# A change to a kernel

A Trainium2 kernel in raw Bass. Each change is traced through the code before it is run; then its result is given, and at the end why.

## The inputs

From the reference program:

~~~python
D_MODEL = 2048
BATCH = 1
SEQ = 256
DEPTH = 1
ATTN_HEAD_DIM = 64
D_ATTN = D_MODEL // 2
N_ATTN_HEADS = D_ATTN // ATTN_HEAD_DIM
ROT_DIM = ATTN_HEAD_DIM // 4
ROPE_THETA = 500000.0
DILATED_PATTERNS = ((128, 1), (512, 4), (2048, 16))
ATTN_BLOCK = 128
SSM_HEAD_DIM = 64
D_SSM = D_MODEL // 2
N_SSM_HEADS = D_SSM // SSM_HEAD_DIM
SSM_GROUPS = 4
SSM_STATE = 128
CONV_WIDTH = 4
SSD_CHUNK = 128
D_CONV = D_SSM + 2 * SSM_GROUPS * SSM_STATE
DT_MIN = 1e-3
DT_MAX = 1e-1
D_MIX = D_ATTN + D_SSM
D_IN = 3 * D_ATTN + D_SSM + D_CONV + N_SSM_HEADS
N_MEM = 256
N_CROSS_HEADS = 4
CROSS_HEAD_DIM = 128
D_CROSS = N_CROSS_HEADS * CROSS_HEAD_DIM
D_FF = 4 * D_MODEL
EPS = 1e-6
PLE_DIM = 256
RMS_EPS = 1e-6
N_HEADS = 16
QK_NOPE_DIM = 128
QK_ROPE_DIM = 64
V_HEAD_DIM = 128
QK_HEAD_DIM = QK_NOPE_DIM + QK_ROPE_DIM
Q_LORA_RANK = 768
KV_LORA_RANK = 512
ROPE_THETA_2 = 10000.0
Q_BLOCK = 128
D_RNN = D_MODEL
RNN_BLOCKS = 16
RNN_BLOCK_DIM = D_RNN // RNN_BLOCKS
LRU_C = 8.0
def setup_inputs(seed=0):
    out = dict(first_inputs(seed))
    for name, value in second_inputs(seed + 1).items():
        if name != "x":
            out[name + "_2"] = value
    return out
def setup_inputs(seed=0):
    import zlib
    import numpy as np
    out = dict(_drawn_inputs(seed))
    spreads = {}
    factors = {'g_q': 4.307,
     'g_k': 3.848,
     'g_attn_out': 3.756,
     'conv_b': 3.072,
     'g_ssm_out': 4.007,
     'g_cross': 8.0,
     'g_mem': 8.0,
     'g_cq': 8.0,
     'g_ck': 8.0,
     'g_mlp': 2.855,
     'b_gate_2': 62.296,
     'q_norm_2': 8.0,
     'kv_norm_2': 5.996,
     'conv_b_2': 41.584,
     'b_rg_a_2': 200.0,
     'b_rg_x_2': 64.0,
     'ple_norm_2': 200.0,
     'w_rg_a_2': 64.0,
     'w_rg_x_2': 7.306,
     'lru_lambda_2': 60.336,
     'ffn_norm_2': 8.0,
     'w_peer_q_2': 4.476,
     'peer_subkeys_2': 4.473,
     'peer_u_2': 4.93,
     'peer_v_2': 4.438,
     'p_2': 6.385,
     'w_ple_gate_2': 8.0,
     'w_ple_proj_2': 6.396}
    for name, (base, spread) in spreads.items():
        noise = np.random.default_rng([zlib.crc32(name.encode()), seed]).standard_normal(out[name].shape)
        drawn = base * np.exp(spread * noise) if base else spread * noise
        out[name] = jnp.asarray(drawn.astype(out[name].dtype))
    for name, factor in factors.items():
        out[name] = (out[name] * factor).astype(out[name].dtype)
    return out
~~~

## The kernel

This version passes the check below. Parts that the changes do not touch are left out, as marked.

~~~python
from contextlib import ExitStack
import numpy as np
import concourse.bass as bass
from concourse import mybir
F32 = mybir.dt.float32
U32 = mybir.dt.uint32
I32 = mybir.dt.int32
R32 = mybir.dt.float32r
ALU = mybir.AluOpType
ACT = mybir.ActivationFunctionType
AXX = mybir.AxisListType.X
NEG = -1e30
EPS = 1e-6
T = 256
# ... lines 15 to 35 left out
class Queue:
    def __init__(self, sem, chain):
        self.sem, self.chain, self.n, self.ops, self.seen = sem, chain, 0, [], {}
    def wait(self, toks):
        for t in toks:
# ... lines 41 to 46 left out
            if self.seen.get(key, 0) < v:
                self.seen[key] = v
                self.ops.append((0, sem, v))
# ... lines 50 to 57 left out
    def tok(self):
        return (self.sem, self.n, id(self))
# ... lines 60 to 70 left out
class Slot:
    def __init__(self, ap, sem):
        self.ap, self.sem, self.n, self.free = ap, sem, 0, None
        SLOTS.append(self)
    def fill(self, q, fn, *toks):
        q.wait([self.free, *toks])
        self.n += 16
        q.ops.append((2, fn, self.sem))
# ... lines 79 to 81 left out
        self.ap, self.free = ap, None
class Ring:
    def __init__(self, items):
        self.items, self.at = items, 0
    def next(self):
        self.at += 1
        return self.items[(self.at - 1) % len(self.items)]
def step(g):
    if g is not None:
        try:
            next(g)
        except StopIteration:
            pass
def drain(g):
    for _ in g:
        pass
def pipeline(gens):
    live = []
    gens = list(gens)
    while gens or live:
        if gens:
            live.append(gens.pop(0))
        for g in list(live):
            try:
                next(g)
            except StopIteration:
                live.remove(g)
        yield
def twice(g):
    for _ in g:
        step(g)
        yield
def build(nc, A, out):
    ctx = ExitStack()
    with ctx:
# ... lines 117 to 122 left out
        X = sb("X", [128, 16, T])
# ... lines 124 to 134 left out
        TMP = sb("TMP", [128, 2, 1024])
        RS = sb("RS", [128, 2, T])
        SM = sb("SM", [128, 512])
        GT = sb("GT", [128, T])
        KEEP = sb("KEEP", [128, 4, T])
        RX, CX = KEEP[:, 2, :], KEEP[:, 3, :]
        PS = [ctx.enter_context(nc.psum_tensor(f"ps{i}", [128, 512], F32)) for i in range(8)]
        def con(name):
            o, n = co[name]
            return CON[:, o:o + n]
        def vec(name, i=0, n=1):
            o = vo[name][0] + i
            return VEC[:, o:o + n]
        PE = Queue(sem("s_pe"), False)
        V = Queue(sem("s_v"), True)
        S = Queue(sem("s_a"), True)
# ... lines 151 to 155 left out
        norm_bank = Bank(PS[3][:, :])
        score_banks = Ring([Bank(PS[4][:, :]), Bank(PS[5][:, :])])
        tr_bank = Bank(PS[6][:, :])
        out_bank = Bank(PS[7][:, :])
        tmp_free = [None, None]
        tmp_at = [0]
        rs_free = [None, None]
        rs_at = [0]
        def big(o, n):
            return BIG[:, o:o + n]
        def chunks(o, n):
            return BIG[:, o:o + n * T].rearrange("p (c t) -> p c t", t=T)
        def mm(o, l, r, start, stop, *toks, inc=False):
            return PE(lambda e: e.matmul(o, l, r, start=start, stop=stop, skip_group_check=True), *toks, inc=inc)
# ... lines 170 to 172 left out
        def act(o, i, f, *toks, bias=0.0, scale=1.0, acc=None):
            if acc is not None:
                return S(lambda e: e.activation(o, i, f, bias=bias, scale=scale, accum_out=acc), *toks)
            return S(lambda e: e.activation(o, i, f, bias=bias, scale=scale), *toks)
# ... lines 177 to 182 left out
        def tt(o, a, b, op, *toks):
            return V(lambda e: e.tensor_tensor(o, a, b, op), *toks)
# ... lines 185 to 190 left out
        def load(dst, src, name, q=None):
            s = Slot(dst, sem(name))
# ... lines 193 to 195 left out
        XQ = [Slot(X[:, 4 * i:4 * i + 4, :], sem(f"s_x{i}")) for i in range(4)]
# ... lines 197 to 203 left out
        def split(src, hi, lo, toks, war=None):
# ... lines 205 to 248 left out
        def dense(n, K, cw, a, evac, bg=None, parts=1):
            c = 0
            for _ in range(n):
                if parts > 1:
                    assert cw == 128
                b = None
                for u in range(parts):
                    p, t = take(K * cw)
                    for j in range(cw // 128):
                        if u == 0:
                            b = dense_banks.next()
                        x, k0 = (a[u], 0) if isinstance(a, list) else (a, u * K)
                        for k in range(K):
                            last = products(b.ap[:, 0:T], p, k * cw + j * 128, x, k0 + k, u == 0 and k == 0,
                                            u == parts - 1 and k == K - 1, t, b.free, end=(k == K - 1))
                        p.free = last
                        if u == parts - 1:
                            b.free = evac(c, b.ap[:, 0:T], last)
                            c += 1
                    step(bg)
            return last
        def dense_tok(n, K, cw, a, evac, bg=None, parts=1):
            for c in range(n):
                bs = [dense_banks.next() for _ in range(2)]
                for u in range(parts):
                    p, t = take(K * cw)
                    for i, b in enumerate(bs):
                        o = b.ap[:, 0:cw]
                        for k in range(K):
# ... lines 278 to 282 left out
                            last = mm(o, xl, wh, False, end, inc=(k == K - 1))
# ... lines 284 to 288 left out
        class Squares:
            def __init__(self, nch):
                self.nch, self.n, self.todo = nch, 0, []
            def add(self, src, m, *toks):
                i = tmp_at[0] % 2
                tmp_at[0] += 1
                sq = TMP[:, i, 0:m * T].rearrange("p (c t) -> p c t", t=T)
                a = act(sq, src, ACT.Square, *toks, tmp_free[i])
                self.todo.append((i, sq, m, a))
            def flush(self):
                for i, sq, m, a in self.todo:
                    for k in range(m):
                        self.last = mm(norm_bank.ap[:, 0:T], con("ones"), sq[:, k, :], self.n == 0,
                                       self.n == self.nch - 1, a, norm_bank.free, inc=(k == m - 1))
                        self.n += 1
                    tmp_free[i] = self.last
                self.todo = []
        def tmp():
# ... lines 307 to 314 stand in the diff
            sq = Squares(nch)
            for c0 in range(0, nch, 4):
                m = min(4, nch - c0)
                sq.add(src[:, c0:c0 + m, :], m, toks if len(toks) < nch else toks[c0:c0 + m])
                yield
                sq.flush()
            return sq
        def rms_steps(src, nch, dst, gain, n, toks, war=None, sq=None, keep=None, d0=0, scale=None):
            R = scale
            if R is None:
                if sq is None:
                    sq = yield from sums(src, nch, toks)
                sq.flush()
# ... lines 328 to 334 stand in the diff
                if keep is None:
                    i, buf = tmp()
                else:
                    i, buf = None, keep[:, c0:c0 + m, :]
                for c in range(m):
                    t = stt(buf[:, c, :], src[:, c0 + c, :], gain(c0 + c), R, ALU.mult, ALU.mult, toks,
                            war if i is None else tmp_free[i])
                if scale is None:
                    rs_free[r] = t
                t = dst.cut(buf[:, 0:m, :], d0 + c0, m, t, war)
                if i is not None:
                    tmp_free[i] = t
                c0 += m
                yield
        def rms(*args, **kw):
            drain(rms_steps(*args, **kw))
            return V.tok()
        def head_rstd(src, nch, per, n, toks, dst):
# ... lines 353 to 358 stand in the diff
                sq = TMP[:, i, :].rearrange("p (c t) -> p c t", t=T)
# ... lines 360 to 382 stand in the diff
                                        self.a.hi[:, c, :].bitcast(F32), ALU.mult, ALU.subtract, hi, self.war)
# ... lines 384 to 391 stand in the diff
            return tt(o, ps, RX, ALU.mult, *toks)
        def columns(row, c0):
            for i in range(2):
                p = tr(tr_bank.ap[:, i * 128:i * 128 + 128], row[:, i * 128:i * 128 + 128], V.tok(), tr_bank.free,
                       inc=(i == 1))
            tr_bank.free = vcopy(SM[:, c0:c0 + 2], tr_bank.ap[:, 0:256:128], p)
            return tr_bank.free
        def residual(c, ps, tok):
            xt[c] = tt(X[:, c, :], X[:, c, :], ps, ALU.add, tok)
            xn[0].add(c, xt[c])
            return xt[c]
        def residual_only(c, ps, tok):
# ... lines 404 to 410 stand in the diff
                v = stt(P.ap, b.ap, scale, mask, ALU.mult, ALU.add, t, P.free)
                b.free = v
                V(lambda e: e.tensor_reduce(den[:, 0:2], P.ap.rearrange("p (a k) -> p a k", a=2), AXX, ALU.max,
                                            negate=True))
                m = V.tok()
                for i in range(2):
                    a = act(P.ap[:, i * T:i * T + T], P.ap[:, i * T:i * T + T], ACT.Exp, m,
                            bias=den[:, i:i + 1], acc=den[:, 2 + i:3 + i])
            else:
                V(lambda e: e.tensor_reduce(den[:, 0:2], b.ap.rearrange("p (a k) -> p a k", a=2), AXX, ALU.max,
                                            negate=True), t)
                m = ts(den[:, 0:2], den[:, 0:2], scale, None, ALU.mult, None)
                for i in range(2):
                    a = act(P.ap[:, i * T:i * T + T], b.ap[:, i * T:i * T + T], ACT.Exp, m, P.free,
                            bias=den[:, i:i + 1], scale=scale, acc=den[:, 2 + i:3 + i])
                b.free = a
            recip(den[:, 4:6], den[:, 2:4], a)
# ... lines 428 to 435 stand in the diff
                       v, tr_bank.free, inc=(n == len(blocks) - 1))
            P.free = t
            w = 128 * len(blocks)
            a = scopy(PT.ap[:, 0:w], tr_bank.ap[:, 0:w], t, PT.free)
            tr_bank.free = a
            yield
            lo, hi = o.base_partition() if callable(o.base_partition) else o.base_partition, o.shape[0]
            ob = out_bank.ap[lo:lo + hi, 0:T]
            mm(ob, vl(0), PT.ap[:, 0:T], True, False, a, out_bank.free, otok)
            if causal:
                t = mm(out_bank.ap[lo:lo + hi, 128:T], vl(1), PT.ap[:, T:T + 128], False, True, inc=True)
            else:
                t = mm(ob, vl(1), PT.ap[:, T:2 * T], False, True, inc=True)
            PT.free = t
            out_bank.free = scopy(o, ob, t)
            yield
        class Buf:
            def __init__(self, ap):
                self.ap, self.free = ap, None
# ... lines 455 to 464 left out
        VT = big(4096, 2048).rearrange("p (i d) -> p i d", i=2)
        Z = chunks(6144, 8)
        XBC = chunks(8192, 16)
# ... lines 468 to 500 left out
        dense(16, 8, 128, h1, evac_qk, g_an, parts=2)
        drain(g_an)
        qkr = [None] * 16
        def norm_rope():
# ... lines 505 to 507 left out
            for c in range(16):
                b = score_banks.next()
                for j in range(2):
                    t = mm(b.ap[64 * j:64 * j + 64, 0:T], con("ident")[0:32, 2 * c + j:2 * c + j + 1].to_broadcast([32, 64]),
                           rb, True, True, t_r, b.free, inc=(j == 1))
                t = stt(QK[:, c, :], QK[:, c, :], vec("g_q" if c < 8 else "g_k"), b.ap[:, 0:T], ALU.mult, ALU.mult, t)
# ... lines 514 to 516 left out
                yield
                b = score_banks.next()
                p = mm(b.ap[:, 0:T], con("rot1"), QK[:, c, :], True, True, t, b.free, inc=True)
                rt = TMP[:, 1, 0:T]
                t = tt(rt, b.ap[:, 0:T], CS1[:, 1, :], ALU.mult, p, t_cs[0], tmp_free[1])
                b.free = t
                tt(QK[:, c, :], QK[:, c, :], CS1[:, 0, :], ALU.mult, p)
                qkr[c] = tt(QK[:, c, :], QK[:, c, :], rt, ALU.add)
                tmp_free[1] = qkr[c]
# ... lines 526 to 532 stand in the diff
            yield
        def before():
            yield from norm_rope()
            yield from mem_sums()
        g_nr = before()
        t_v = [None]
        def evac_v(i, c0, n, ps, tok):
# ... lines 540 to 546 stand in the diff
            c, lo = h // 2, 64 * (h % 2)
            q, k = QK[lo:lo + 64, c, :], QK[lo:lo + 64, 8 + c, :]
            def score(b, free):
                for i in range(2):
                    t = mm(b[:, i * T:i * T + T], q[:, i * 128:i * 128 + 128], k, True, True,
# ... lines 552 to 559 stand in the diff
        def evac_dt(c, ps, tok):
            t = tt(DT, ps[0:16, :], RX[0:16, :], ALU.mult, tok)
            t_dt[0] = ts(DT, DT, vec("dt_bias")[0:16, :], None, ALU.add, None)
            return t
        dense(1, 8, 128, h1, evac_dt, g_nr, parts=2)
        t_zs = [None] * 8
        t_xbc = [None] * 16
        CK = chunks(2048, 4)
        CV = big(3072, 1024).rearrange("p (i d) -> p i d", i=2)
        def log1p_exp(x, m, y, z, p, tok):
            ts(m, x, 0.0, None, ALU.max, None, tok)
            ts(y, x, -1.0, None, ALU.mult, None)
            t = tt(y, x, y, ALU.min)
            t = act(y, y, ACT.Exp, t)
            ts(z, y, 2.0, None, ALU.add, None, t)
            recip(z, z)
            tt(y, y, z, ALU.mult)
            tt(z, y, y, ALU.mult)
            ts(p, z, 1.0 / 17, None, ALU.mult, None)
            for d in (15, 13, 11, 9, 7, 5, 3):
                stt(p, p, 1.0 / d, z, ALU.add, ALU.mult)
            stt(p, p, 1.0, y, ALU.add, ALU.mult)
            return stt(x, p, 2.0, m, ALU.mult, ALU.add)
        DA = SM[0:16, 0:T]
        ACS = KEEP[0:16, 1, :]
        ACT_ = SM[:, 320:352].rearrange("p (i h) -> p i h", i=2)
        DTT = SM[:, 352:384].rearrange("p (i h) -> p i h", i=2)
        SSB = 14848
        CB = big(SSB, 256).rearrange("p (i l) -> p i l", i=2)
        EE = [big(SSB + 256 + 256 * i, 256) for i in range(2)]
        WW = [Buf(big(SSB + 768 + 256 * i, 256)) for i in range(2)]
        ECS = [Buf(big(SSB + 1280 + 128 * i, 128)) for i in range(2)]
        XW = Buf(SM[:, 384:448])
        PV = Buf(SM[:, 448:512])
        sst = [None] * 8
        def ssd_pre():
            xx = [TMP[0:16, i, j * T:j * T + T] for i in range(2) for j in range(2)]
            V.wait([tmp_free[0], tmp_free[1]])
            t = log1p_exp(DT, *xx, t_dt[0])
            tmp_free[0] = tmp_free[1] = t
            yield
            yield
            al = SM[0:16, 288:289]
            a = act(al, vec("a_log")[0:16, :], ACT.Exp, t)
            ts(DA, DT, al, -1.0, ALU.mult, ALU.mult, a)
            for i in range(2):
                V(lambda e, i=i: e.tensor_tensor_scan(ACS[:, i * 128:i * 128 + 128], con("ones")[0:16, :],
                                                      DA[:, i * 128:i * 128 + 128], 0.0, ALU.mult, ALU.add))
# ... lines 608 to 610 left out
            for src, dst in ((ACS, ACT_), (DT, DTT)):
                for i in range(2):
                    p = tr(tr_bank.ap[:, i * 16:i * 16 + 16], src[:, i * 128:i * 128 + 128], t, tr_bank.free,
                           inc=(i == 1))
# ... lines 615 to 626 left out
        def ssd_x(c0):
            while t_xbc[c0] is None or t_xbc[15] is None:
                yield
            yield
            for i in range(2):
                for c in range(c0, c0 + 4):
                    p = tr(tr_bank.ap[:, (c - c0) * 128:(c - c0) * 128 + 128], XBC[:, c, i * 128:i * 128 + 128],
                           t_xbc[c], tr_bank.free, inc=(c == c0 + 3))
                tr_bank.free = t_xst[0] = vcopy(XST[:, i, c0 * 128:c0 * 128 + 512], tr_bank.ap[:, :], p)
                yield
        t_acs, t_bt, t_xst = [None], [None], [None]
        cbt = [None]
        def ssd_head(h):
            g, c, lo = h // 4, h // 2, 64 * (h % 2)
            Bg, Cg = XBC[:, 8 + g, :], XBC[:, 12 + g, :]
            if h % 4 == 0:
                sb_ = score_banks.next()
                for i in range(2):
                    p = mm(sb_.ap[:, i * 128:i * 128 + 128], Bg[:, i * 128:i * 128 + 128],
                           Cg[:, i * 128:i * 128 + 128], True, True, sb_.free, t_xbc[8 + g], t_xbc[12 + g], inc=(i == 1))
                sb_.free = cbt[0] = tt(CB, sb_.ap[:, 0:T].rearrange("p (i l) -> p i l", i=2),
                                       con("triu").unsqueeze(1).to_broadcast([128, 2, 128]), ALU.mult, p)
            k = h % 2
            sb_ = score_banks.next()
            p = mm(sb_.ap[:, 0:T], con("ident")[0:16, h:h + 1].to_broadcast([16, 128]), ACS, True, True,
                   sb_.free, t_acs[0], inc=True)
            E_ = EE[k]
            for i in range(2):
                t = ts(E_[:, i * 128:i * 128 + 128], sb_.ap[:, i * 128:i * 128 + 128], ACT_[:, i, h:h + 1], 0.0,
                       ALU.subtract, ALU.min, p)
# ... lines 657 to 662 stand in the diff
                t = stt(WW[k].ap[:, i * 128:i * 128 + 128], E_[:, i * 128:i * 128 + 128], DTT[:, i, h:h + 1],
                        CB[:, i, :], ALU.mult, ALU.mult, WW[k].free)
            t = tt(ECS[k].ap, ECS[k].ap, Cg[:, 128:T], ALU.mult, t_xbc[12 + g])
            yield
            p = mm(tr_bank.ap[:, 0:64], BT[:, g * 128:g * 128 + 128], XW.ap, True, True, t_xw, t_bt[0], tr_bank.free, inc=True)
            XW.free = p
            a = scopy(PV.ap, tr_bank.ap[:, 0:64], p, PV.free)
            tr_bank.free = a
            yield
            ob = out_bank.ap[lo:lo + 64, 0:T]
            xs = XST[:, :, h * 64:h * 64 + 64]
            mm(ob[:, 0:128], xs[:, 0, :], WW[k].ap[:, 0:128], True, True, t, t_xst[0], out_bank.free)
            mm(ob[:, 128:T], xs[:, 1, :], WW[k].ap[:, 128:T], True, False)
            p = mm(ob[:, 128:T], PV.ap, ECS[k].ap, False, True, a, inc=True)
            WW[k].free = ECS[k].free = PV.free = p
            y = XBC[lo:lo + 64, c, :]
            t = stt(y, y, vec("d_skip", c)[lo:lo + 64, :], ob, ALU.mult, ALU.add, p)
            out_bank.free = t
            sst[c] = tt(Z[lo:lo + 64, c, :], Z[lo:lo + 64, c, :], y, ALU.mult, t_zs[c])
            yield
        def head_norm(src, toks, g):
            rb = SM[0:4, 0:T]
            t_r = head_rstd(src, 4, 1, 128, toks, rb)
            yield
            for c in range(4):
                b = score_banks.next()
                t = mm(b.ap[:, 0:T], con("ident")[0:4, c:c + 1].to_broadcast([4, 128]), rb, True, True, t_r, b.free,
                       inc=True)
                b.free = stt(src[:, c, :], src[:, c, :], vec(g), b.ap[:, 0:T], ALU.mult, ALU.mult, t)
                yield
        t_attn, t_memcut, ckt = [None], [None], [None] * 4
        mxa = Act(bigr(4096, 8), bigr(0, 8))
        mxs = Act(bigr(16384, 8), bigr(18432, 8))
        def mixers():
            yield from g_nr
            yield from ssd_pre()
            APT[0].free = [tmp_free[0], tmp_free[1]]
            yield from pipeline(attn(h) for h in range(16))
            tmp_free[1] = [tmp_free[1], APT[0].free]
            t_attn[0] = [PE.tok(), S.tok()]
# ... lines 703 to 721 stand in the diff
                                 [sst[2 * g + 1]], t_memcut, d0=2 * g)
        g_bg = mixers()
        def evac_z(c, ps, tok):
            t = scaled(Z[:, c, :], ps, tok)
            if c % 4 == 3:
                z = act(Z[:, c - 3:c + 1, :], Z[:, c - 3:c + 1, :], ACT.Silu, t)
                for j in range(c - 3, c + 1):
                    t_zs[j] = z
            return t
        dense(8, 8, 128, h1, evac_z, g_bg, parts=2)
        ctok = [None] * 16
        def conv(dst, ps, w, b, tok):
            t_ps = scaled(CX, ps, tok)
            t = ts(dst, CX, w(3), b, ALU.mult, ALU.add)
# ... lines 736 to 748 left out
        late = []
        for c in range(17):
            if c < 16:
                late.append(act(mh.hi[:, c, :], MEM[:, c, :], ACT.Identity, t_mem, t_hfree, scale=vec("g_mem", c)))
            if c:
                mh.tok[c - 1] = stt(mh.lo[:, c - 1, :], MEM[:, c - 1, :], vec("g_mem", c - 1),
                                    mh.hi[:, c - 1, :].bitcast(F32), ALU.mult, ALU.subtract, late[c - 1], t_hfree)
        t_memcut[0] = V.tok()
        assert t_attn[0] is not None
        def evac_ck(c, ps, tok):
            ckt[c] = tt(CK[:, c, :], ps, KEEP[:, 0, :], ALU.mult, tok, t_attn[0])
            return ckt[c]
        dense(4, 8, 128, mh, evac_ck, twice(g_bg), parts=2)
        t_cv = [None]
        def evac_cv(i, c0, n, ps, tok):
            t_cv[0] = act(CV[:, i, c0:c0 + n], ps, ACT.Identity, tok, t_rm[0], scale=SM[:, 291 + i:292 + i])
            return t_cv[0]
# ... lines 766 to 772 stand in the diff
        def evac_cq(c, ps, tok):
            cqt[0] = scaled(CQ[:, c, :], ps, tok)
            return cqt[0]
        t_hfree = dense(4, 8, 128, hc, evac_cq, parts=2)
        drain(head_norm(CQ, [cqt[0]], "g_cq"))
        t_cqn = V.tok()
        CP = [Buf(big(4096 + 512 * i, 512)) for i in range(3)]
        CPT = Buf(big(5632, 512))
        cot = [None] * 4
        def cross(h):
            def score(b, free):
                for i in range(2):
                    t = mm(b[:, i * T:i * T + T], CQ[:, h, i * 128:i * 128 + 128], CK[:, h, :], True, True,
                           t_cqn, t_ckn[0], free, inc=(i == 1))
                return t
            den = SM[:, 256 + 8 * (h % 4):264 + 8 * (h % 4)]
# ... lines 789 to 791 left out
        drain(pipeline(cross(h) for h in range(4)))
# ... lines 793 to 814 left out
        CKV, KR, C_Q = chunks(8192, 4), chunks(9216, 1), chunks(9472, 6)
# ... lines 816 to 821 left out
        MASK = Slot(con("mask"), sem("s_mask"))
# ... lines 823 to 829 left out
        c2t = {}
        LOW = BIG[:, 8192:8192 + 11 * T].rearrange("p (c t) -> p c t", t=T)
        def evac_low(c, ps, tok):
            c2t[c] = scaled(LOW[:, c, :], ps, tok, t_bfree)
            return c2t[c]
        dense(11, 8, 128, hn, evac_low, parts=2)
        xrt = [None] * 16
        ytk = [None] * 16
        def evac_xr(c, ps, tok):
            V.wait([t_bfree])
            t_ps, xrt[c] = conv(XR[:, c, :], ps, lambda j: vec("conv_w2", 4 * c + j), vec("conv_b2", c), tok)
            return t_ps
        RA = BIG[:, 17664:18688].rearrange("p (c t) -> p c t", t=T)
        RI = BIG[:, 18688:19712].rearrange("p (c t) -> p c t", t=T)
        RM = TMP[:, 0, :].rearrange("p (c t) -> p c t", t=T)
        def rglru():
            t_prev = None
# ... lines 847 to 852 stand in the diff
                    mm(bk.ap[:, 0:T], WRG[:, c * 128:c * 128 + 128], XR[:, c, :], True, True, t_rg, xrt[c], bk.free)
                    p = mm(bk.ap[:, T:2 * T], WRG[:, 2048 + c * 128:2048 + c * 128 + 128], XR[:, c, :], True, True,
                           inc=True)
                    a = act(RA[:, j, :], bk.ap[:, 0:T], ACT.Sigmoid, p, t_prev, bias=vec("b_a", c))
                    a = act(RI[:, j, :], bk.ap[:, T:2 * T], ACT.Sigmoid, p, bias=vec("b_x", c))
                    bk.free = a
                    t = ts(RA[:, j, :], RA[:, j, :], NSP[:, c:c + 1], None, ALU.mult, None, a)
                    yield
                t = tt(RI, RI, XR[:, c0:c0 + 4, :], ALU.mult)
                a = act(RM, RA, ACT.Tanh, t, tmp_free[0], scale=-1.0)
                a = act(RA, RA, ACT.Exp, t)
                yield
                sq = TMP[:, 1, :].rearrange("p (c t) -> p c t", t=T)
# ... lines 866 to 878 left out
        dense(16, 8, 128, hn, evac_xr, g_rg, parts=2)
# ... lines 880 to 890 left out
        dense(16, 8, 128, hn, evac_yr, g_rg, parts=2)
# ... lines 892 to 899 left out
        dense(16, 8, 128, hn, evac_gate(GR, 16), parts=2)
        t_hfree = dense(16, 8, 128, hn, evac_gate(GA_, 0), parts=2)
        ys = hs_act()
        for c in range(0, 16, 4):
            ys.cut(YR[:, c:c + 4, :], c, 4, ym[c], t_hfree)
        t_yfree = V.tok()
        def rope2(buf, tok):
            bk = score_banks.next()
            p = mm(bk.ap[:, 0:T], con("rot2"), buf, True, True, tok, bk.free, inc=True)
            rt = TMP[:, 1, 0:T]
            t = tt(rt, bk.ap[:, 0:T], CS1[:, 1, :], ALU.mult, p, tmp_free[1], t_trig)
            bk.free = t
            tt(buf, buf, CS1[:, 0, :], ALU.mult, p)
# ... lines 913 to 928 stand in the diff
        V2 = [HF[:, 1, 2048:4096], big(4096, 2048)]
        qt2 = {}
        qpt = [None] * 8
        def evac_uq(c, ps, tok):
            if c < 16:
                qt2[c] = scopy(QN[:, c, :], ps, tok, xo[0])
                return qt2[c]
            qt2[c] = scopy(QP[:, c - 16, :], ps, tok, t_yo)
            return qt2[c]
        t_uq = dense(24, 6, 128, cqs, evac_uq)
# ... lines 939 to 946 left out
        def evac_v2(i, c0, n, ps, tok):
            v2t[0] = scopy(V2[i][:, c0:c0 + n], ps, tok, t_yo, t_uq)
            return v2t[0]
        dense_tok(8, 4, 256, cks, evac_v2)
        MP = [Buf(big(6144, 512)), Buf(big(6656, 512)), Buf(big(7168, 512))]
        t_ckfree = PE.tok()
        MPT = Buf(TMP[:, 0, 0:384])
        mot = [None] * 16
        def mla(h):
            lo = 64 * (h % 2)
            def score(b, free):
                for i in range(2):
# ... lines 959 to 965 stand in the diff
                V.wait([t_mask])
            if h == 0:
                MPT.free = tmp_free[0]
            den = SM[:, 256 + 8 * (h % 4):264 + 8 * (h % 4)]
            yield from softmax_head(MP[h % 3], MPT, den, score, 192.0 ** -0.5, con("mask"), True,
                                    lambda kt: V2[kt][:, h * 128:h * 128 + 128], QN[:, h, :], v2t[0])
            mot[h] = S.tok()
        g_ml = pipeline(mla(h) for h in range(16))
        drain(g_ml)
        tmp_free[0] = MPT.free
# ... lines 976 to 986 left out
        dense(16, 8, 128, os_, evac_ao, parts=2)
        xn[0] = Normed("ffn_norm", PE.tok())
        dense(16, 8, 128, mix, residual, parts=2)
# ... lines 990 to 1006 left out
        gs = Ring([Slot(big(12288 + 2048 * i, 2048), sem(f"s_r{i}")) for i in range(4)])
        def scoring():
# ... lines 1009 to 1022 left out
            for g in range(4):
                while pqt[4 * g + 3] is None:
                    yield
                for i in range(2):
                    bk = score_banks.next()
# ... lines 1028 to 1053 left out
        def route(i, h):
            while sct[i][h // 2] is None:
                yield
            V.wait([sct[i][h // 2], tmp_free[0]])
# ... lines 1058 to 1090 left out
        late = [False]
        def values(i, h, t):
            g, d, den = part(i, h)
            stt(g, g, den[:, 1:2], d, ALU.mult, ALU.mult, t)
            for k in range(16 * h, 16 * h + 16):
                s, t = gather(A["peer_v"], i, k)
                if k == 0:
                    t = ts(ACC[:, i, :], s.ap, GA[:, i, 0:1], None, ALU.mult, None, t, t_hfree)
                else:
                    t = stt(ACC[:, i, :], s.ap, GA[:, i, k:k + 1], ACC[:, i, :], ALU.mult, ALU.add, t)
                s.free = acct[i] = t
                yield
        def part(i, h):
            n = 384 + 2 * (8 * i + h)
            return GA[:, i, 16 * h:16 * h + 16], DOT[:, i, 16 * h:16 * h + 16], SM[:, n:n + 2]
        def experts():
            work = [(i, h) for h in range(8) for i in range(2)]
            routes, ready = chain(work), []
            for i, h in work:
                while ext[i][h] is None:
                    if sct[i][h // 2] is None:
                        yield
                    else:
                        step(routes)
                g, d, den = part(i, h)
# ... lines 1116 to 1127 stand in the diff
            for head in ready:
                yield from values(*head)
        def chain(work):
            for i, h in work:
                yield from route(i, h)
        g_sc, g_ex = scoring(), experts()
        def beside():
            while True:
                step(g_sc)
                step(g_ex)
                yield
        t_hfree = dense(16, 8, 128, hp, evac_pq, beside(), parts=2)
        drain(g_sc)
        t_pqfree = [PE.tok(), S.tok()]
        late[0] = True
# ... lines 1143 to 1152 left out
        for n, _ in enumerate(g_ex):
# ... lines 1154 to 1156 left out
        for c0 in range(0, 16, 2):
            bk = score_banks.next()
# ... lines 1159 to 1174 left out
        sq = Squares(16)
        dense(16, 8, 128, hg, evac_pg, parts=2)
# ... lines 1177 to 1191 left out
        def _(e):
            SP.play(e)
        @block.gpsimd
        def _(e):
            G.play(e)
        @block.scalar
        def _(e):
            S.play(e)
        @block.vector
        def _(e):
            V.play(e)
        @block.tensor
        def _(e):
# ... lines 1205 to 1243 left out
def kernel(**inp):
# ... lines 1245 to 1302 left out
    vec = {
# ... lines 1304 to 1325 left out
~~~

## The check

Each version is built for the chip and then run in the instruction-level simulator with its race detector on. The run must end, and the outputs must be finite and agree with the reference within bounds. A version can fail by a data race, a semaphore race, a deadlock, NaN or inf, wrong values, a read of memory that it has not written, or a refusal by the build. The simulator fills memory that was never written with NaN and refuses most reads of bytes that still belong to an earlier tile.

## Change 1, to the kernel above

~~~diff
--- before.py
+++ after.py
@@ -307,8 +307,8 @@
             i = tmp_at[0] % 2
             tmp_at[0] += 1
             return i, TMP[:, i, :].rearrange("p (c t) -> p c t", t=T)
-        def rstd(sq, dst, n, *war):
-            a = act(dst, norm_bank.ap[:, 0:T], ACT.Sqrt, sq.last, *war, bias=con("eps"), scale=1.0 / n)
+        def rstd(last, dst, n, *war):
+            a = act(dst, norm_bank.ap[:, 0:T], ACT.Sqrt, last, *war, bias=con("eps"), scale=1.0 / n)
             norm_bank.free = a
             recip(dst, dst, a)
         def sums(src, nch, toks):
@@ -328,7 +328,7 @@
                 r = rs_at[0] % 2
                 rs_at[0] += 1
                 R = RS[:, r, :]
-                rstd(sq, R, n, rs_free[r])
+                rstd(sq.last, R, n, rs_free[r])
             c0 = 0
             while c0 < nch:
                 m = min(1 if c0 == 0 else 3 if c0 == 1 else 4, nch - c0)
@@ -353,6 +353,7 @@
             rows = nch * per
             name, w = ("sel2", 30) if per == 2 else ("sel1", 3)
             sel = con(name)
+            bk = score_banks.next()
             for c0 in range(0, nch, 4):
                 i = tmp_at[0] % 2
                 tmp_at[0] += 1
@@ -360,23 +361,34 @@
                 a = act(sq, src[:, c0:c0 + 4, :], ACT.Square, toks, tmp_free[i])
                 for k in range(4):
                     c = c0 + k
-                    p = mm(norm_bank.ap[0:rows, 0:T], sel[:, w - per * c:w - per * c + rows], sq[:, k, :],
-                           c == 0, c == nch - 1, a, norm_bank.free, inc=(k == 3))
+                    p = mm(bk.ap[0:rows, 0:T], sel[:, w - per * c:w - per * c + rows], sq[:, k, :],
+                           c == 0, c == nch - 1, a, bk.free, inc=(k == 3))
                 tmp_free[i] = p
-            a = act(dst, norm_bank.ap[0:rows, 0:T], ACT.Sqrt, p, bias=con("eps")[0:rows, :], scale=1.0 / n)
-            norm_bank.free = a
+            a = act(dst, bk.ap[0:rows, 0:T], ACT.Sqrt, p, bias=con("eps")[0:rows, :], scale=1.0 / n)
+            bk.free = a
             return recip(dst, dst, a)
         class Normed:
             def __init__(self, gain, war, a=None):
                 self.a, self.gain, self.war = a or hs_act(), gain, war
-                self.sq, self.late = Squares(16), []
+                self.late, self.n, self.todo, self.free = [], 0, [], [list(tmp_free)] * 8
             def add(self, c, tok, m=1):
                 for j in range(c, c + m):
                     hi = act(self.a.hi[:, j, :], X[:, j, :], ACT.Identity, tok, self.war, scale=vec(self.gain, j))
                     self.low()
                     self.late.append((j, hi))
-                self.sq.flush()
-                self.sq.add(X[:, c:c + m, :], m, tok)
+                s = c % 8
+                sq = TMP[:, s // 4, s % 4 * T:(s % 4 + m) * T].rearrange("p (c t) -> p c t", t=T)
+                self.todo.append((s, sq, m, act(sq, X[:, c:c + m, :], ACT.Square, tok, self.free[s:s + m])))
+                if len(self.todo) > 2:
+                    self.flush()
+            def flush(self):
+                s, sq, m, a = self.todo.pop(0)
+                for k in range(m):
+                    self.n += 1
+                    self.last = mm(norm_bank.ap[:, 0:T], con("ones"), sq[:, k, :], self.n == 1, self.n == 16, a,
+                                   norm_bank.free, inc=(k == m - 1))
+                for k in range(s, s + m):
+                    self.free[k] = self.last
             def low(self):
                 for c, hi in self.late:
                     self.a.tok[c] = stt(self.a.lo[:, c, :], X[:, c, :], vec(self.gain, c),
@@ -384,8 +396,10 @@
                 self.late = []
             def done(self):
                 self.low()
-                self.sq.flush()
-                rstd(self.sq, RX, 2048, V.tok())
+                while self.todo:
+                    self.flush()
+                tmp_free[0] = tmp_free[1] = self.last
+                rstd(self.last, RX, 2048, V.tok())
                 return self.a
         xn = [None]
         def scaled(o, ps, *toks):
@@ -404,7 +418,7 @@
             xt[c] = tt(X[:, c, :], X[:, c, :], ps, ALU.add, tok)
             return xt[c]
         xt = [t_x[c // 4] for c in range(16)]
-        def softmax_head(P, PT, den, score, scale, mask, causal, vl, o, otok):
+        def softmax_head(P, PT, den, score, scale, mask, causal, vl, o, otok, ahead=2):
             b = score_banks.next()
             t = score(b.ap, b.free)
             if mask is not None:
@@ -428,8 +442,8 @@
             for i in range(2):
                 n = 128 if causal and i == 0 else T
                 v = ts(P.ap[:, i * T:i * T + n], P.ap[:, i * T:i * T + n], den[:, 4 + i:5 + i], None, ALU.mult, None)
-            yield
-            yield
+            for _ in range(ahead):
+                yield
             blocks = [(0, 0), (1, 0), (1, 1)] if causal else [(0, 0), (1, 0), (0, 1), (1, 1)]
             for n, (i, k) in enumerate(blocks):
                 t = tr(tr_bank.ap[:, n * 128:n * 128 + 128], P.ap[:, i * T + k * 128:i * T + k * 128 + 128],
@@ -526,7 +540,7 @@
                 yield
         def mem_sums():
             sq = yield from sums(MEM, 16, [t_mem])
-            rstd(sq, KEEP[:, 0, :], 2048)
+            rstd(sq.last, KEEP[:, 0, :], 2048)
             yield
             yield
             t_rm[0] = columns(KEEP[:, 0, :], 291)
@@ -540,7 +554,7 @@
             t_v[0] = act(VT[:, i, c0:c0 + n], ps, ACT.Identity, tok, t_rv[0], scale=SM[:, 289 + i:290 + i])
             return t_v[0]
         dense_tok(4, 4, 256, h1, evac_v, twice(g_nr), parts=4)
-        AP_ = [Buf(big(14848 + 512 * i, 512)) for i in range(3)]
+        AP_ = [Buf(big(o, 512)) for o in (12288, 14848, 15360, 15872)]
         APT = [Buf(TMP[:, 1, 512:896])]
         atok = [None] * 8
         def attn(h):
@@ -552,8 +566,8 @@
                            qkr[c], qkr[8 + c], free, inc=(i == 1))
                 return t
             den = SM[:, 256 + 8 * (h % 4):264 + 8 * (h % 4)]
-            yield from softmax_head(AP_[h % 3], APT[0], den, score, 1.0, con("mask"), True,
-                                    lambda kt: VT[:, kt, h * 64:h * 64 + 64], q, t_v[0])
+            yield from softmax_head(AP_[h % 4], APT[0], den, score, 1.0, con("mask"), True,
+                                    lambda kt: VT[:, kt, h * 64:h * 64 + 64], q, t_v[0], 3)
             atok[c] = S.tok()
         DT = GT[0:16, :]
         t_dt = [None]
@@ -657,6 +671,7 @@
             a = act(ECS[k].ap, sb_.ap[:, 128:T], ACT.Exp, t, ECS[k].free)
             sb_.free = a
             a = act(E_, E_, ACT.Exp, t)
+            yield
             t_xw = ts(XW.ap, XST[:, 0, h * 64:h * 64 + 64], E_[:, 127:128], DTT[:, 0, h:h + 1], ALU.mult, ALU.mult, a,
                       XW.free, t_xst[0])
             for i in range(2):
@@ -703,19 +718,13 @@
             yield from rms_steps(QT, 8, mxa, lambda c: vec("g_attn", c), 1024, t_attn, t_attn)
             yield from ssd_b()
             yield from ssd_x(0)
-            for g in range(4):
-                if g == 2:
-                    yield from ssd_x(4)
-                yield from pipeline(ssd_head(h) for h in range(4 * g, 4 * g + 4))
-                while t_memcut[0] is None:
-                    yield
-                if g:
-                    yield from ssm_norm(g - 1)
+            yield from pipeline(ssd_head(h) for h in range(8))
+            yield from ssd_x(4)
+            while t_memcut[0] is None:
+                yield
+            yield from pipeline([ssm_norm(0), *(ssd_head(h) for h in range(8, 12)), ssm_norm(1),
+                                 *(ssd_head(h) for h in range(12, 16)), ssm_norm(2)])
             yield from ssm_norm(3)
-            while ckt[3] is None:
-                yield
-            yield from head_norm(CK, ckt, "g_ck")
-            t_ckn[0] = V.tok()
         t_ckn = [None]
         def ssm_norm(g):
             yield from rms_steps(Z[:, 2 * g:2 * g + 2, :], 2, mxs, lambda c: vec("g_ssm", 2 * g + c), 256,
@@ -766,7 +775,10 @@
         t_hfree = dense_tok(2, 4, 256, mh, evac_cv, twice(g_bg), parts=4)
         drain(g_bg)
         xn[0] = Normed("g_cross", t_hfree)
-        t_mx = dense(16, 8, 128, [mxa, mxs], residual, parts=2)
+        g_ck = head_norm(CK, ckt, "g_ck")
+        t_mx = dense(16, 8, 128, [mxa, mxs], residual, g_ck, parts=2)
+        drain(g_ck)
+        t_ckn[0] = V.tok()
         hc = xn[0].done()
         CQ = chunks(0, 4)
         cqt = [None]
@@ -847,6 +859,7 @@
             for c0 in range(0, 16, 4):
                 while xrt[c0 + 3] is None:
                     yield
+                yield
                 for j in range(4):
                     c = c0 + j
                     bk = score_banks.next()
@@ -913,16 +926,20 @@
             t = tt(buf, buf, rt, ALU.add)
             tmp_free[1] = t
             return t
-        t_kr = rope2(KR[:, 0, :], c2t[10])
         cqs = Act(bigr(4096, 6), bigr(4096 + 6 * T, 6))
-        rms(C_Q, 6, cqs, lambda c: vec("q_norm", c), 768, [c2t[10]], t_yfree)
         cks = Act(bigr(4096 + 12 * T, 4), bigr(9472, 4))
-        rms(CKV, 4, cks, lambda c: vec("kv_norm", c), 512, [c2t[10]], V.tok())
+        t_kr = [None]
+        def low_norms():
+            yield from rms_steps(C_Q, 6, cqs, lambda c: vec("q_norm", c), 768, [c2t[10]], t_yfree)
+            yield from rms_steps(CKV, 4, cks, lambda c: vec("kv_norm", c), 512, [c2t[10]], V.tok())
+            t_kr[0] = rope2(KR[:, 0, :], c2t[10])
         xo = [None]
         def evac_yo(c, ps, tok):
             xo[0] = tt(XR[:, c, :], GR[:, c, :], ps, ALU.mult, tok, gtok[16 + c])
             return xo[0]
-        t_yo = dense(16, 8, 128, ys, evac_yo, parts=2)
+        g_low = low_norms()
+        t_yo = dense(16, 8, 128, ys, evac_yo, g_low, parts=2)
+        drain(g_low)
         QN = GR
         QP = HF[:, 0, 0:2048].rearrange("p (c t) -> p c t", t=T)
         K2 = HF[:, :, :].rearrange("p a b -> p (a b)")[:, 2048:6144].rearrange("p (c t) -> p c t", t=T)
@@ -959,7 +976,7 @@
                     mm(b[:, i * T:i * T + T], QN[:, h, i * 128:i * 128 + 128], K2[:, h, :], True, False,
                        qt2[h], k2t[h], free, v2t[0])
                     t = mm(b[:, i * T:i * T + T], QP[lo:lo + 64, h // 2, i * 128:i * 128 + 128],
-                           KR[lo:lo + 64, 0, :], False, True, qpt[h // 2], t_kr, inc=(i == 1))
+                           KR[lo:lo + 64, 0, :], False, True, qpt[h // 2], t_kr[0], inc=(i == 1))
                 return t
             if h < 3:
                 MP[h].free = t_ckfree
@@ -1116,12 +1133,14 @@
                 a = act(g, g, ACT.Exp, ext[i][h], acc=den[:, 0:1])
                 for k in range(16):
                     dot(i, 16 * h + k)
-                    step(routes)
+                    if not late[0] or k % 4:
+                        step(routes)
                     yield
                 t = act(d, d, ACT.Gelu_apprx_tanh, V.tok())
                 while late[0] and ready:
-                    for _ in values(*ready.pop(0)):
-                        step(routes)
+                    for n, _ in enumerate(values(*ready.pop(0))):
+                        if n % 2:
+                            step(routes)
                         yield
                 recip(den[:, 1:2], den[:, 0:1], a)
                 ready.append((i, h, t))
~~~

### Trace

1. Hunks in order.
   - `rstd` takes a token instead of a Squares object. Its callers `rms_steps`, `mem_sums` and `done` pass `sq.last` or `self.last`.
   - `head_rstd` accumulates in a score bank (PS[4] or PS[5]) instead of `norm_bank`.
   - `Normed` keeps eight TMP sub-slots of T columns with its own `free` list and flushes late.
   - `softmax_head` gains `ahead=2`. `AP_` becomes four buffers (12288, 14848, 15360, 15872), and `attn` passes 3.
   - `ssd_head` gains a `yield` after the two Exp activations.
   - `mixers` runs heads 0-7 in one pipeline, then heads 8-15 with `ssm_norm` items interleaved.
   - `head_norm(CK)` moves beside the residual dense as `g_ck`.
   - `rglru` gains a yield.
   - `low_norms` runs beside the `ys` dense, and `t_kr` becomes a list.
   - `experts` steps `routes` less often.

2. `rstd(last, ...)`: each printed caller passes a PE token. Callers inside the left-out lines cannot be seen. `sums` returns only after `sq.flush()`, so `sq.last` exists at `rstd(sq.last, KEEP[:, 0, :], 2048)`. Closed for the printed code.

3. `head_rstd`: is the score bank handed over safely? `bk = score_banks.next()` is taken, the matmuls wait on `bk.free`, and `bk.free = a` follows the Sqrt. The function contains no yield, so no other generator can take the same bank in between. The first matmul has start at `c == 0`, and nobody else writes the bank meanwhile. Closed by `bk.free = a`.

4. `Normed` alone: for single adds, c=0 gives s=0, c=8 gives s=0 again. By c=8 the todo list has been trimmed to two entries (c=6, 7), so c=0 is flushed and `self.free[0]` holds its matmul token. For m=4, s alternates 0, 4, 0, 4. At c=8 the list holds c=0 and c=4, both unflushed, since `len(self.todo) > 2` is false with two entries. An m=4 caller would then overwrite slot 0 with no wait for its matmul, which is queued later. No printed line calls `add` with m=4; the first norm's lines are left out, so this stays open and carries no weight.

5. `Normed` beside `g_ck`: `xn[0] = Normed("g_cross", t_hfree)` copies `tmp_free` before `head_norm` uses TMP. Does the first residual Square overwrite TMP while the `head_rstd` matmuls still read it? The dense steps `g_ck` after u=0 of n=0, before any evacuation. `head_rstd` then issues Square, four matmuls, and a Sqrt on the scalar queue that waits for `p`. The residual's Square comes later on that same scalar queue, hence after the wait on `p` was met. The wait in `act(dst, bk.ap[0:rows, 0:T], ACT.Sqrt, p, ...)` orders them. No accumulation in `norm_bank` is touched, because `head_rstd` no longer uses it.

6. `attn` with ahead 3: in pipeline round s, head s runs its softmax, and head s-3 transposes P. Head s+4 reuses `AP_[s % 4]` in round s+4, after `P.free = t` was set in round s+3. APT is written in one stage and consumed in the next, and older generators step first, so `PT.free = t` precedes the next `scopy`. What lay at 12288 before is in left-out lines. The count of four buffers fits.

7. `ssd_head` with the extra yield. Stages now:
   - A: score matmul, `E_`, `a = act(ECS[k].ap, sb_.ap[:, 128:T], ACT.Exp, t, ECS[k].free)`, Exp of E_.
   - B: XW, WW, `t = tt(ECS[k].ap, ECS[k].ap, Cg[:, 128:T], ...)`.
   - C: matmul into tr_bank, `scopy(PV.ap, ...)`.
   - D: output matmuls, `p = mm(ob[:, 128:T], PV.ap, ECS[k].ap, False, True, a, inc=True)`, `WW[k].free = ECS[k].free = PV.free = p`.

   `pipeline` adds one generator per round and steps the oldest first. Round 0: A(0). Round 1: B(0), A(1). Round 2: C(0), B(1), A(2). Round 3: D(0), C(1), B(2), A(3).

8. Do the two-deep buffers still suffice? `ECS` has two entries and `k = h % 2`. A(2) in round 2 writes ECS[0] while `ECS[0].free` is still None: only D(0), in round 3, sets it. Before the change stages A and B were one, so head 0's last stage ran in round 2 ahead of head 2's first, and `ECS[0].free` was already set. Now the Exp of head 2 goes onto ECS[0] without any wait for head 0's last matmul, and that matmul is not even queued yet.

9. Might other waits order them? The scalar queue in round 2 is `scopy(PV)` of head 0, then Exp into ECS[0] for head 2, then Exp of E_. D(0)'s matmuls wait on `t` (head 0's vector multiply), `t_xst[0]`, `out_bank.free`, and `a`, the PV copy. That copy is before the ECS Exp on the scalar queue, so its token does not cover the Exp. Earlier PE work in round 2 is C(0) (waits `t_xw`, `t_bt[0]`, `tr_bank.free`) and the score matmul of A(2), which feeds the Exp. None of these waits for it. In the other direction, the Exp is given only the vector token `t` of A(2) and `ECS[0].free`, which is None, and nothing ahead of it on the scalar queue waits for D(0). So the scalar write and the PE read of ECS[0] are unordered: a data race. The Trainium skill's architecture page says engines synchronise only through semaphores and that unsynchronised access to the same memory is a real hazard.

10. The middle and the end: A(s) overwrites ECS[s % 2] before D(s-2) in every round from 2. In the mixed pipeline, heads 8 to 11 also follow each other without a gap, so A(10) hits head 8. A finished Exp would also leave head 0's matmul with head 2's unmultiplied values, so the numbers would be wrong as well, but only at the final comparison.

11. The other buffers of that function: WW is written in B(2), round 3, after D(0) set its free. EE is read in B(0), round 1, before A(2). XW and PV are each handed on in the next round, after their reader has been issued. Only ECS is short.

12. `mixers` order: `ssm_norm(2)` starts in round 10, while head 11 starts in round 4 and reaches D in round 7, so `sst[5]` is set. Successive `ssm_norm` items are five rounds apart and each lasts four steps, so `norm_bank` is not shared. `ssd_x(4)` runs before head 8.

13. `low_norms`: `t_kr[0]` is set before `mla` reads it, through `drain(g_low)`. `norm_bank` has no other user in `evac_yo`. The added yields in `rglru` and `experts` alter only interleaving as far as printed.

14. Weighing: the ECS race follows from the fixed round order and holds on every schedule, since no semaphore relates the pair. Wrong values would come later, at the comparison. The m=4 question in `Normed` depends on unseen lines. The forecast is that the race detector reports ECS between the scalar Exp and the PE matmul.

Verdict before the run: it fails with a data race (chance of passing: 4 in 100).

### Result

The version failed with a data race.

~~~text
RaceCondition: Single-core race (core 0)
WRITE(TMP) without proper synchronization with prior op READ(TMP) which is PE instruction #1, but this WRITE is only synchronized with PE instructions through #0.
Prior Instruction I-17293 :  PE Matmult wait:S[s_a]>=9 out=[dt.float32@ps3_set:[[512, 128], [1, 256]]] in=[dt.float32@TMP_set:[[2048, 128], [1, 256]], dt.float32@CON_set+128:[[1239, 128], [1, 128]]] start_tensor_calc=True stop_tensor_calc=False tile_size=(128, 128) tile_position=(0, 0) 
Current Instruction I-3717 : ACT Activation wait:S[s_a]>=18 out=[dt.float32@TMP_set:[[2048, 128], [1, 1024]]] in=[dt.float32@X_set+2048:[[4096, 128], [1, 1024]], 0, 1, 0] func=ActivationFunctionType.Square  update:S[s_a]++1
~~~

## Trying a fix

Step 4 found this: `X_set+2048` is c=8, whose 1024-column Square, waiting on `s_a>=18`, overwrites slot 0 with no wait for PE #1, waiting on `s_a>=9`, which reads it. A repair must flush the overlapping entry before `self.free` is read. Steps 8 and 9 found the same slip in `ECS`; it is mended too.

~~~diff
--- before.py
+++ after.py
@@ -378,4 +378,6 @@
                     self.late.append((j, hi))
                 s = c % 8
+                while self.todo and s <= self.todo[0][0] < s + m:
+                    self.flush()
                 sq = TMP[:, s // 4, s % 4 * T:(s % 4 + m) * T].rearrange("p (c t) -> p c t", t=T)
                 self.todo.append((s, sq, m, act(sq, X[:, c:c + m, :], ACT.Square, tok, self.free[s:s + m])))
@@ -669,8 +671,7 @@
                 t = ts(E_[:, i * 128:i * 128 + 128], sb_.ap[:, i * 128:i * 128 + 128], ACT_[:, i, h:h + 1], 0.0,
                        ALU.subtract, ALU.min, p)
-            a = act(ECS[k].ap, sb_.ap[:, 128:T], ACT.Exp, t, ECS[k].free)
-            sb_.free = a
             a = act(E_, E_, ACT.Exp, t)
             yield
+            sb_.free = act(ECS[k].ap, sb_.ap[:, 128:T], ACT.Exp, t, ECS[k].free)
             t_xw = ts(XW.ap, XST[:, 0, h * 64:h * 64 + 64], E_[:, 127:128], DTT[:, 0, h:h + 1], ALU.mult, ALU.mult, a,
                       XW.free, t_xst[0])
@@ -678,5 +679,5 @@
                 t = stt(WW[k].ap[:, i * 128:i * 128 + 128], E_[:, i * 128:i * 128 + 128], DTT[:, i, h:h + 1],
                         CB[:, i, :], ALU.mult, ALU.mult, WW[k].free)
-            t = tt(ECS[k].ap, ECS[k].ap, Cg[:, 128:T], ALU.mult, t_xbc[12 + g])
+            t = tt(ECS[k].ap, ECS[k].ap, Cg[:, 128:T], ALU.mult, t_xbc[12 + g], sb_.free)
             yield
             p = mm(tr_bank.ap[:, 0:64], BT[:, g * 128:g * 128 + 128], XW.ap, True, True, t_xw, t_bt[0], tr_bank.free, inc=True)
~~~

At c=8 and c=12 the overlapping entry is flushed first, so the Square waits for its matmuls. The `ECS` Exp now follows the last stage of head h-2, which sets `ECS[k].free`, and the multiply waits for that Exp. The new risk is a score bank held over one yield, but its head resumes before the next head takes a bank. No space is added. Left-out users of 12288 or of TMP could still hide a fault. Chance of passing: 77 in 100.

The patched version passed the check.

The check ended with no race, values within bounds; the patched version was not run on a chip. It cures the fault: four-chunk adds flush the overlapping entry first, and single adds keep their late flush. They give up one pending four-chunk call. The `ECS` hunks give up the Exp queued a stage before its multiply and hold the score bank over one yield. No run tested them alone.

## Why change 1 failed

The rule is the message's: a write must be synchronised with the earlier read. The architecture page of the Trainium skill says engines synchronise only through semaphores. Before the change `self.sq.flush()` ran ahead of `self.sq.add`, and `tmp_free[i]` guarded each half of TMP. By the code a chip is exposed too: the Square could replace chunks 0 to 3 before TensorE sums them. Not run.

The trace in hindsight. The forecast of a data race was right. The cause it rests on is not the reported one.

Step 4 worked out the real fault and then set it aside as it "carries no weight" because the caller is left out. The message settles that doubt: four-chunk adds occur.

Step 14 is false in "the race detector reports ECS": it reported TMP. Step 13 is false in "The added yields in `rglru` and `experts`": the diff adds a yield in `rglru` but none in `experts`, where it only steps `routes` less often. This has no bearing on the fault.

Step 10 is false in "in every round from 2". In the mixed pipeline `ssm_norm(1)` stands between heads 11 and 12, so A(12) follows D(10) in round 6 and A(13) follows D(11) in round 7.

The ECS fault of steps 8 and 9 stands by the code: A(2) is queued in round 2 and D(0) in round 3. No run shows it alone. The patched version lacks it: the Exp into ECS moved past the yield into B, and B(2) follows D(0) in round 3.

To carry over. When a change defers the reads of a recycled buffer, count pending chunks, not queue entries, for the widest call the parameter allows. Where the slot's stored token is the write's only guard, check that the reader is queued and its token stored before the next write to the same slot is queued.
